# A change to a kernel

A Trainium2 kernel in raw Bass. Each change is traced through the code before it is run; then its result is given, and at the end why.

## The inputs

From the reference program:

~~~python
D_MODEL = 1024
BATCH = 1
SEQ = 4096
DEPTH = 1
CHUNK = 64
N_MIXERS = 4
HEAD_DIM = 64
W_MIX = D_MODEL
N_HEADS = W_MIX // HEAD_DIM
N_KV_HEADS = 4
KV_W = N_KV_HEADS * HEAD_DIM
SWA_WINDOW = 128
SWA_PREV_CHUNKS = SWA_WINDOW // CHUNK - 1
CHUNK_PREV = 8
REL_CLIP = 128
CONV_WIDTH = 3
N_MEM = 256
MEM_HEADS = 4
MEM_HEAD_DIM = 128
MEM_W = MEM_HEADS * MEM_HEAD_DIM
BRANCH_W = W_MIX + MEM_W
DECAY_LORA = 64
ICLR_LORA = 64
RWKV_HEADS = N_HEADS
RWKV_HEAD_DIM = HEAD_DIM
GN_EPS = 64e-5
NORM_EPS = 1e-6
NEG_INF = -1e30
P_A = 3 * W_MIX
P_B = W_MIX + 2 * KV_W
P_C = 3 * W_MIX
P_D = 3 * W_MIX + DECAY_LORA + ICLR_LORA
P_MIX = (P_A, P_B, P_C, P_D)
kernel_name = 'interleaved_chunk_causal_hybrid_trunk'
_drawn_inputs = setup_inputs
def setup_inputs(seed: int = 0) -> dict:
    key = jax.random.key(seed)
    ks = jax.random.split(key, 26)
    f32 = jnp.float32
    def nrm(k, shape, scale):
        return jax.random.normal(k, shape, f32) * scale
    n_a, n_b, n_c, n_d = _n_of(0), _n_of(1), _n_of(2), _n_of(3)
    extra = BRANCH_W + MEM_W
    return {
        'x': nrm(ks[0], (BATCH, SEQ, D_MODEL), 1.0),
        'mem': nrm(ks[1], (BATCH, N_MEM, D_MODEL), 1.0),
        'pre_norm': 1.0 + nrm(ks[2], (DEPTH, D_MODEL), 0.1),
        'post_norm': 1.0 + nrm(ks[3], (DEPTH, D_MODEL), 0.1),
        'mem_norm': 1.0 + nrm(ks[4], (DEPTH, D_MODEL), 0.1),
        'w_mem_kv': nrm(ks[5], (DEPTH, D_MODEL, 2 * MEM_W), D_MODEL ** -0.5),
        'w_out': nrm(ks[6], (DEPTH, BRANCH_W, D_MODEL), BRANCH_W ** -0.5),
        'w_in_a': nrm(ks[7], (n_a, D_MODEL, P_A + extra), D_MODEL ** -0.5),
        'conv_a': nrm(ks[8], (n_a, CONV_WIDTH, W_MIX), CONV_WIDTH ** -0.5),
        'w_in_b': nrm(ks[9], (n_b, D_MODEL, P_B + extra), D_MODEL ** -0.5),
        'sinks_b': nrm(ks[10], (n_b, N_HEADS), 1.0),
        'w_in_c': nrm(ks[11], (n_c, D_MODEL, P_C + extra), D_MODEL ** -0.5),
        'relbias_c': nrm(ks[12], (n_c, N_HEADS, 2 * REL_CLIP + 1), 0.5),
        'w_in_d': nrm(ks[13], (n_d, D_MODEL, P_D + extra), D_MODEL ** -0.5),
        'mu_d': jax.random.uniform(ks[14], (n_d, P_D), f32, 0.0, 1.0),
        'w0_d': jax.random.uniform(ks[15], (n_d, W_MIX), f32, -2.0, 4.0),
        'w2_d': nrm(ks[16], (n_d, DECAY_LORA, W_MIX), DECAY_LORA ** -0.5),
        'a0_d': nrm(ks[17], (n_d, W_MIX), 0.5),
        'a2_d': nrm(ks[18], (n_d, ICLR_LORA, W_MIX), ICLR_LORA ** -0.5),
        'kk_d': 0.85 + nrm(ks[19], (n_d, W_MIX), 0.1),
        'ka_d': 1.0 + nrm(ks[20], (n_d, W_MIX), 0.1),
        'rk_d': nrm(ks[21], (n_d, W_MIX), 0.1),
        'lnw_d': 1.0 + nrm(ks[22], (n_d, W_MIX), 0.1),
        'lnb_d': nrm(ks[23], (n_d, W_MIX), 0.02),
    }
def setup_inputs(seed=0):
    import zlib
    import numpy as np
    out = dict(_drawn_inputs(seed))
    spreads = {}
    factors = {'mem_norm': 7.083}
    for name, (base, spread) in spreads.items():
        noise = np.random.default_rng([zlib.crc32(name.encode()), seed]).standard_normal(out[name].shape)
        drawn = base * np.exp(spread * noise) if base else spread * noise
        out[name] = __import__('jax').numpy.asarray(drawn.astype(out[name].dtype))
    for name, factor in factors.items():
        out[name] = (out[name] * factor).astype(out[name].dtype)
    return out
~~~

## The kernel

This version passes the check below. Parts that the changes do not touch are left out, as marked.

~~~python
from contextlib import ExitStack
import concourse.bass as bass
from concourse import mybir
P = 128
D = 1024
SEQ = 4096
T = 512
NT = SEQ // T
SUB = T // P
KT = D // P
HK = KT // 2
CONV = 3
HALO = CONV - 1
MH = 4
HD = 128
NM = 256
MT = NM // P
BR = D + MH * HD
BT = BR // P
HALF = 512
EPS = 1e-6
SCALE = HD ** -0.5
MACROS = NT // 2
PAIRS = 20
PRODUCTS = 7
ALL_PAIRS = MACROS * PAIRS
UNITS0 = PAIRS * PRODUCTS
KINDS = ["q", "q", "m", "m"] + ["c", "u", "b", "g"] * 4
R1, R5, R6, R3, R7, R2, R4 = range(PRODUCTS)
SLOTS = 6
UNIT = 2 * HALF
KV_BLOCKS = 2 * MH
KV_AFTER = [3 * PAIRS + 10 + b for b in range(KV_BLOCKS)]
UNIT_OF = {}
KV_UNIT = {}
for _p in range(ALL_PAIRS):
    for _r in range(PRODUCTS):
        UNIT_OF[_p, _r] = len(UNIT_OF) + len(KV_UNIT)
    if _p in KV_AFTER:
        for _h in range(2):
            KV_UNIT[KV_AFTER.index(_p), _h] = len(UNIT_OF) + len(KV_UNIT)
ALL_UNITS = len(UNIT_OF) + len(KV_UNIT)
BUILT = {u: n for n, u in enumerate(sorted([u for (p, r), u in UNIT_OF.items() if p < PAIRS] + list(KV_UNIT.values())))}
LOADS = {}
for _u in range(ALL_UNITS):
    if _u not in BUILT:
        LOADS[_u] = sum(1 for v in LOADS if v % SLOTS == _u % SLOTS) + 1
def count(kinds, p):
    return sum(KINDS[n % PAIRS] in kinds for n in range(p))
def trunk(nc, x, x_t, mem, in_gains, post_g, conv, w_in, w_kv, w_out, out):
    f32 = mybir.dt.float32
    f32r = mybir.dt.float32r
    ALU = mybir.AluOpType
    ACT = mybir.ActivationFunctionType
    AX = mybir.AxisListType
    with ExitStack() as ctx:
        base = -(-nc.sbuf_base // 64) * 64
        KB = 1024
        def at(name, offset, shape, dt=f32):
            return nc.alloc_sbuf_tensor_at(name, [P] + list(shape), dt, offset=base + offset)
        def sem(name):
            return ctx.enter_context(nc.semaphore(name))
        hop_hi = at("hop_hi", 0, [PRODUCTS, HK, T], f32r)
        hop_lo = at("hop_lo", 56 * KB, [PRODUCTS, HK, T], f32r)
        slots = at("slots", 112 * KB, [SLOTS, 2, HALF], f32r)
        X_AT = 136 * KB
        x_in = at("x_in", X_AT, [2, KT, T])
        raw_b = at("raw_b", X_AT + 24 * KB, [4, HALF])
        Z_AT = 168 * KB
        zb = at("zb", Z_AT, [4, HALO + T])
        M_AT = Z_AT + 4 * (HALO + T) * 4
        mix = at("mix", M_AT, [4, T])
        raw_a = at("raw_a", M_AT, [4, HALF])
        U_AT = M_AT + 8 * KB
        s1 = at("s1", U_AT, [T])
        p5 = at("p5", U_AT + 2 * KB, [T])
        u2 = at("u2", U_AT + 4 * KB, [T])
        ut = at("ut", U_AT + 6 * KB, [2, T])
        st = at("st", U_AT + 10 * KB, [T])
        Q_AT = U_AT + 12 * KB
        sqt = at("sqt", Q_AT, [2, T])
        acc = at("acc", Q_AT + 4 * KB, [T])
        S_AT = Q_AT + 6 * KB
        st_w = at("st_w", S_AT, [2, HALF])
        C_AT = S_AT + 4 * KB
        ones = at("ones", C_AT, [P])
        ident = at("ident", C_AT + 512, [P])
        conv_w = at("conv_w", C_AT + 1024, [KT, CONV])
        z_halo = at("z_halo", C_AT + 1152, [KT, HALO])
        gains = at("gains", C_AT + 1216, [2, KT])
        eps = at("eps", C_AT + 1280, [1])
        rmax = at("rmax", C_AT + 1312, [SUB])
        nmax = at("nmax", C_AT + 1344, [SUB])
        rsum = at("rsum", C_AT + 1376, [SUB])
        rinv = at("rinv", C_AT + 1408, [SUB])
        ysq = at("ysq", C_AT + 1440, [2, 2])
        yms = at("yms", C_AT + 1472, [2])
        ysd = at("ysd", C_AT + 1504, [2])
        yrs = at("yrs", C_AT + 1536, [2])
        mem_in = at("mem_in", X_AT, [KT, NM])
        mem_hi = at("mem_hi", X_AT + 8 * KB, [KT, NM], f32r)
        mem_lo = at("mem_lo", X_AT + 16 * KB, [KT, NM], f32r)
        raw_kv = at("raw_kv", X_AT + 24 * KB, [2, HALF])
        k_hi = at("k_hi", X_AT, [MH, NM], f32r)
        k_lo = at("k_lo", X_AT + 4 * KB, [MH, NM], f32r)
        v_hi = at("v_hi", X_AT + 28 * KB, [MT, MH * HD], f32r)
        v_lo = at("v_lo", Q_AT, [MT, MH * HD], f32r)
        v_t = at("v_t", Q_AT + 4 * KB, [NM])
        wo_hi = at("wo_hi", 0, [BT, D], f32r)
        wo_lo = at("wo_lo", 48 * KB, [BT, D], f32r)
        wo_raw = at("wo_raw", 96 * KB, [4, D])
        gc_hi = at("gc_hi", 96 * KB, [KT, T], f32r)
        gc_lo = at("gc_lo", 112 * KB, [KT, T], f32r)
        gm_hi = at("gm_hi", 128 * KB, [MH, T], f32r)
        gm_lo = at("gm_lo", X_AT + 8 * KB, [MH, T], f32r)
        q_hi = at("q_hi", X_AT + 16 * KB, [T], f32r)
        q_lo = at("q_lo", X_AT + 18 * KB, [T], f32r)
        pt_hi = at("pt_hi", X_AT + 20 * KB, [MT, T], f32r)
        pt_lo = at("pt_lo", X_AT + 24 * KB, [MT, T], f32r)
        mem_raw = at("mem_raw", Z_AT, [MH, T])
        conv_raw = at("conv_raw", Z_AT + 8 * KB, [KT, P])
        q_raw = at("q_raw", Z_AT + 12 * KB, [T])
        m_raw = at("m_raw", Z_AT + 14 * KB, [T])
        probs = at("probs", Z_AT + 16 * KB, [SUB, NM])
        x_res = at("x_res", Z_AT + 20 * KB, [2, D])
        junk = at("junk", Q_AT + 4 * KB, [T])
        post_gain = at("post_gain", S_AT, [D])
        psum = ctx.enter_context(nc.psum_tensor("banks", [P, 8, HALF], f32))
        bank_a = [psum[:, 0, :], psum[:, 1, :]]
        bank_x = psum[:, 2, :]
        bank_b = psum[:, 3, :]
        token_sums = psum[:, 4, :]
        kv_out = psum[:, 5, 0:NM]
        v_turned = psum[:, 6, 0:NM]
        scores = psum[:, 4:6, :].rearrange("p a (b m) -> p (a b) m", b=2)
        probs_t = psum[:, 6:8, :]
        mem_o = psum[:, 6, :]
        w_split = nc.dram_tensor("w_split", [UNITS0, P, UNIT], f32, kind="Internal").ap()
        q_kept = nc.dram_tensor("q_kept", [MACROS, MH, 2, P, T], f32, kind="Internal").ap()
        m_kept = nc.dram_tensor("m_kept", [MACROS, MH, 2, P, T], f32, kind="Internal").ap()
        g_kept = nc.dram_tensor("g_kept", [MACROS, KT, 2, P, T], f32, kind="Internal").ap()
        consts_set = sem("consts_set")
        small_dma = sem("small_dma")
        post_dma = sem("post_dma")
        x_dma = [sem(f"x_dma{n}") for n in range(4)]
        raw_dma = sem("raw_dma")
        slot_dma = [sem(f"slot_dma{n}") for n in range(SLOTS)]
        slot_kept = [sem(f"slot_kept{n}") for n in range(SLOTS)]
        q_kept_dma = sem("q_kept_dma")
        m_kept_dma = sem("m_kept_dma")
        g_kept_dma = sem("g_kept_dma")
        mem_dma = sem("mem_dma")
        kv_dma = sem("kv_dma")
        w_sum = sem("w_sum")
        w_hi = sem("w_hi")
        w_lo = sem("w_lo")
        unit_done = sem("unit_done")
        sq_done = sem("sq_done")
        acc_done = sem("acc_done")
        sums_done = sem("sums_done")
        sd_done = sem("sd_done")
        rs_done = sem("rs_done")
        normed = sem("normed")
        t_made = sem("t_made")
        hop_hi_done = sem("hop_hi_done")
        hop_lo_done = sem("hop_lo_done")
        s1_done = sem("s1_done")
        p5_done = sem("p5_done")
        u2_done = sem("u2_done")
        c12_done = sem("c12_done")
        c22_done = sem("c22_done")
        c11_done = sem("c11_done")
        copied = sem("copied")
        silu_done = sem("silu_done")
        z_done = sem("z_done")
        halo_in = sem("halo_in")
        halo_out = sem("halo_out")
        tap2_done = sem("tap2_done")
        tap1_done = sem("tap1_done")
        tap0_done = sem("tap0_done")
        b_used = sem("b_used")
        gated = sem("gated")
        mem_hi_done = sem("mem_hi_done")
        mem_lo_done = sem("mem_lo_done")
        kv_hi_done = sem("kv_hi_done")
        kv_lo_done = sem("kv_lo_done")
        v_copied = sem("v_copied")
        v_turned_done = sem("v_turned_done")
        wo_dma = [sem(f"wo_dma{n}") for n in range(4)]
        wo_hi_done = sem("wo_hi_done")
        wo_lo_done = sem("wo_lo_done")
        conv_dma = sem("conv_dma")
        gc_hi_done = sem("gc_hi_done")
        gc_lo_done = sem("gc_lo_done")
        gm_hi_done = sem("gm_hi_done")
        gm_lo_done = sem("gm_lo_done")
        q_dma = sem("q_dma")
        m_dma = sem("m_dma")
        q_hi_done = sem("q_hi_done")
        q_lo_done = sem("q_lo_done")
        scores_done = sem("scores_done")
        rmax_done = sem("rmax_done")
        nmax_done = sem("nmax_done")
        exp_done = sem("exp_done")
        rinv_done = sem("rinv_done")
        probs_done = sem("probs_done")
        turned_done = sem("turned_done")
        pt_hi_done = sem("pt_hi_done")
        pt_lo_done = sem("pt_lo_done")
        pv_done = sem("pv_done")
        mem_gated = sem("mem_gated")
        group_done = sem("group_done")
        ysq_done = sem("ysq_done")
        yms_done = sem("yms_done")
        ysd_done = sem("ysd_done")
        yrs_done = sem("yrs_done")
        y_scaled = sem("y_scaled")
        y_final = sem("y_final")
        x_res_dma = [sem(f"x_res_dma{n}") for n in range(2)]
        out_dma = [sem(f"out_dma{n}") for n in range(2)]
        block = ctx.enter_context(nc.Block())
        Y11, Y12 = x_in[:, 0, 0:HK, :], x_in[:, 1, 0:HK, :]
        Y21, Y22 = x_in[:, 0, HK:, :], x_in[:, 1, HK:, :]
        Y_OF = [Y11, Y12, Y12, Y22, Y11, Y21, Y21]
        def flat(ap):
            return ap.rearrange("p a b -> p (a b)")
        def sums_of(tile):
            return st if tile == 1 else acc
        def raw_of(p):
            return raw_a if p < 2 else raw_b
        def unit_source(p, r):
            raw = raw_of(p)
            return [raw[:, 0, :], st_w[:, 0, :], st_w[:, 1, :], st_w[:, 0, :], st_w[:, 1, :], raw[:, 1, :], raw[:, 3, :]][r]
        def sums_before(p, r):
            return 4 * p + min(r, 4)
        def conv_group(p):
            return (p // PAIRS) * 4 + (p % PAIRS - 4) // 4
        def prefetch_steps(m):
            return (45, 55, 58), (66, 76, 79)
        @block.sync
        def _(sp):
            def load_raw(p):
                sp.dma_start(flat(raw_of(p)), w_in[p]).then_inc(raw_dma, 16)
            def load_x(n, m):
                tile, half = n % 2, n // 2
                sp.dma_start(x_in[:, tile, half * HK:(half + 1) * HK, :],
                             x_t[2 * m + tile][:, half * HK:(half + 1) * HK, :]).then_inc(x_dma[n], 16)
            def load_unit(u, kept):
                slot = u % SLOTS
                sp.wait_ge(unit_done, u - SLOTS + 1)
                sp.dma_start(flat(slots[:, slot, :, :].bitcast(f32)), w_split[kept]).then_inc(slot_dma[slot], 16)
            load_x(0, 0)
            load_x(2, 0)
            load_raw(0)
            load_x(1, 0)
            load_x(3, 0)
            for u in range(UNITS0):
                p, r = divmod(u, PRODUCTS)
                slot = u % SLOTS
                sp.wait_ge(w_lo, u + 1)
                sp.dma_start(w_split[u], flat(slots[:, slot, :, :].bitcast(f32))).then_inc(slot_kept[slot], 16)
                if r == R4 and p + 1 < PAIRS:
                    if p + 1 == 2:
                        sp.wait_ge(hop_lo_done, R3 + 1)
                    load_raw(p + 1)
                if (p, r) == (3, R4):
                    sp.wait_ge(hop_lo_done, PRODUCTS)
                    for n in range(3):
                        load_x(n, 1)
            load_x(3, 1)
            for n in range(SLOTS):
                sp.wait_ge(slot_kept[n], 16 * len(range(n, UNITS0, SLOTS)))
            for m in range(1, MACROS):
                for i in range(PAIRS):
                    p = m * PAIRS + i
                    for r in range(PRODUCTS):
                        load_unit(UNIT_OF[p, r], i * PRODUCTS + r)
                    if i == 3:
                        sp.wait_ge(hop_lo_done, (m + 1) * PRODUCTS)
                        if m + 1 < MACROS:
                            for n in range(4):
                                load_x(n, m + 1)
                        else:
                            sp.dma_start(mem_in[:], mem).then_inc(mem_dma, 16)
                            sp.dma_start(flat(raw_kv[:]), w_kv[0]).then_inc(kv_dma, 16)
                    if p in KV_AFTER and p != KV_AFTER[-1]:
                        b = KV_AFTER.index(p) + 1
                        sp.wait_ge(w_lo, UNITS0 + 2 * b)
                        sp.dma_start(flat(raw_kv[:]), w_kv[b]).then_inc(kv_dma, 16)
            def load_wo(k):
                if k >= 4:
                    sp.wait_ge(wo_lo_done, k - 3)
                sp.dma_start(wo_raw[:, k % 4, :], w_out[k]).then_inc(wo_dma[k % 4], 16)
            def load_q(n):
                t, h = divmod(n, MH)
                if n:
                    sp.wait_ge(q_lo_done, n)
                sp.dma_start(q_raw[:], q_kept[t // 2, h, t % 2]).then_inc(q_dma, 16)
            def load_m(n):
                t, h = divmod(n, MH)
                if n:
                    sp.wait_ge(mem_gated, n)
                sp.dma_start(m_raw[:], m_kept[t // 2, h, t % 2]).then_inc(m_dma, 16)
            def load_conv(n):
                t, s = divmod(n, SUB)
                if n:
                    sp.wait_ge(gc_lo_done, n)
                src = g_kept[t // 2, :, t % 2, :, s * P:(s + 1) * P].rearrange("j p n -> p j n")
                sp.dma_start(conv_raw[:], src).then_inc(conv_dma, 16)
            sp.wait_ge(unit_done, ALL_UNITS)
            load_wo(0)
            load_wo(1)
            sp.wait_ge(g_kept_dma, 16 * 4 * MACROS)
            sp.wait_ge(q_kept_dma, 16 * 2 * MACROS)
            sp.wait_ge(m_kept_dma, 16 * 2 * MACROS)
            load_q(0)
            load_m(0)
            load_wo(2)
            load_wo(3)
            load_conv(0)
            for step in range(-8, 8 * NT):
                if -8 <= step < -4:
                    load_wo(4 + 2 * (step + 8))
                    load_wo(5 + 2 * (step + 8))
                if step % 2 == 0 and (step + 10) // 2 < NT * MH:
                    load_q((step + 10) // 2)
                if step % 2 and (step + 9) // 2 < NT * MH:
                    load_m((step + 9) // 2)
                if -3 <= step < 0:
                    load_conv(step + 4)
                if step >= 0 and step % 2 == 0 and 4 + step // 2 < NT * SUB:
                    load_conv(4 + step // 2)
        @block.gpsimd
        def _(pool):
            pool.dma_start(gains[:], in_gains).then_inc(small_dma, 16)
            pool.dma_start(conv_w[:], conv).then_inc(small_dma, 16)
            pool.memset(ones[:], 1.0).then_inc(consts_set, 1)
            pool.memset(eps[:], EPS).then_inc(consts_set, 1)
            pool.memset(z_halo[:], 0.0).then_inc(consts_set, 1)
            pool.memset(ident[:], 0.0).then_inc(consts_set, 1)
            pool.wait_ge(consts_set, 4)
            pool.affine_select(out=ident[:], in_=ident[:], compare_op=ALU.not_equal, fill=1.0, base=0,
                               pattern=[[-1, P]], channel_multiplier=1).then_inc(consts_set, 1)
            def kept_as(kept, m, f):
                return kept[m, 2 * f:2 * f + 2].rearrange("f t p n -> p (f t) n")
            for p in range(ALL_PAIRS):
                m, i = divmod(p, PAIRS)
                kind = KINDS[i]
                if kind == "q":
                    pool.wait_ge(c12_done, p + 1)
                    pool.wait_ge(c22_done, p + 1)
                    pool.wait_ge(c11_done, p + 1)
                    pool.wait_ge(copied, count("qc", p) + 1)
                    pool.dma_start(kept_as(q_kept, m, i), zb[:, :, HALO:]).then_inc(q_kept_dma, 16)
                if kind == "m":
                    pool.wait_ge(silu_done, 4 * (count("mg", p) + 1))
                    pool.dma_start(kept_as(m_kept, m, i - 2), mix[:]).then_inc(m_kept_dma, 16)
                if kind == "g":
                    pool.wait_ge(gated, 4 * (count("g", p) + 1))
                    pool.dma_start(kept_as(g_kept, m, (i - 4) // 4), mix[:]).then_inc(g_kept_dma, 16)
            pool.wait_ge(w_lo, UNITS0)
            pool.dma_start(post_gain[:], post_g).then_inc(post_dma, 16)
            def load_residual(n):
                if n >= 2:
                    pool.wait_ge(out_dma[n % 2], 16 * (n // 2))
                pool.dma_start(x_res[:, n % 2, :], x[n * P:(n + 1) * P, :]).then_inc(x_res_dma[n % 2], 16)
            pool.wait_ge(gated, 4 * 4 * MACROS)
            load_residual(0)
            load_residual(1)
            for n in range(NT * SUB):
                pool.wait_ge(y_final, 2 * n + 2)
                pool.dma_start(out[n * P:(n + 1) * P, :], x_res[:, n % 2, :]).then_inc(out_dma[n % 2], 16)
                if n + 2 < NT * SUB:
                    load_residual(n + 2)
            for n in range(2):
                pool.wait_ge(out_dma[n], 16 * NT * SUB // 2)
        @block.scalar
        def _(act):
            def square(tile, k):
                src = x_in[:, tile % 2, k, :] if tile < NT else None
                act.wait_ge(x_dma[tile % 2 + 2 * (k // HK)], 16 * (tile // 2 + 1))
                if k == 0:
                    if tile > 1:
                        act.wait_ge(normed, tile * KT)
                    nc.scalar.activation(sums_of(tile)[:], src, ACT.Square).then_inc(sq_done, 1)
                else:
                    if tile * (KT - 1) + k > 2:
                        act.wait_ge(acc_done, tile * (KT - 1) + k - 2)
                    nc.scalar.activation(sqt[:, k % 2, :], src, ACT.Square).then_inc(sq_done, 1)
            def root(tile, n=T):
                act.wait_ge(sums_done, tile + 1)
                nc.scalar.activation(sums_of(tile)[:, 0:n], token_sums[:, 0:n], ACT.Sqrt, scale=1.0 / D,
                                     bias=eps[:]).then_inc(sd_done, 1)
            def build_hi(u, src):
                slot = u % SLOTS
                if u >= SLOTS:
                    act.wait_ge(unit_done, u - SLOTS + 1)
                    if u < UNITS0:
                        act.wait_ge(slot_kept[slot], 16 * (u // SLOTS))
                nc.scalar.activation(slots[:, slot, 0, :], src, ACT.Copy).then_inc(w_hi, 1)
            def unit_hi(u):
                p, r = divmod(u, PRODUCTS)
                if r in (R1, R2, R4):
                    act.wait_ge(raw_dma, 16 * (p + 1))
                else:
                    act.wait_ge(w_sum, sums_before(p, r))
                build_hi(u, unit_source(p, r))
            def kv_hi(b, half):
                act.wait_ge(kv_dma, 16 * (b + 1))
                build_hi(KV_UNIT[b, half], raw_kv[:, half, :])
            def operand_hi(m, r):
                if m:
                    act.wait_ge(unit_done, UNIT_OF[m * PAIRS - 1, r] + 1)
                if r == R1:
                    act.wait_ge(normed, m * 2 * KT + HK)
                elif r == R5:
                    act.wait_ge(t_made, 4 * m + 1)
                elif r == R6:
                    act.wait_ge(t_made, 4 * m + 2)
                elif r == R3:
                    act.wait_ge(normed, (m + 1) * 2 * KT)
                elif r == R7:
                    act.wait_ge(t_made, 4 * m + 3)
                elif r == R4:
                    act.wait_ge(t_made, 4 * m + 4)
                nc.scalar.activation(hop_hi[:, r, :, :], Y_OF[r], ACT.Copy).then_inc(hop_hi_done, 1)
            def evacuate(p, r):
                m, i = divmod(p, PAIRS)
                kind, a = KINDS[i], bank_a[p % 2]
                if r in (R1, R5, R6, R4):
                    act.wait_ge(unit_done, UNIT_OF[p, r] + 1)
                if r == R1:
                    if p:
                        act.wait_ge(c11_done, p)
                    nc.scalar.activation(s1[:], a, ACT.Copy).then_inc(s1_done, 1)
                elif r == R5:
                    if p:
                        act.wait_ge(c22_done, p)
                    nc.scalar.activation(p5[:], bank_x, ACT.Copy).then_inc(p5_done, 1)
                elif r == R6:
                    if p:
                        act.wait_ge(c12_done, p)
                    nc.scalar.activation(u2[:], a, ACT.Copy).then_inc(u2_done, 1)
                elif r == R4 and kind in "qc":
                    if kind == "c":
                        act.wait_ge(q_kept_dma, 16 * 2 * (m + 1))
                        if conv_group(p):
                            act.wait_ge(tap0_done, 4 * conv_group(p))
                            act.wait_ge(halo_out, 2 * conv_group(p))
                    elif i:
                        act.wait_ge(q_kept_dma, 16 * (2 * m + 1))
                    elif m:
                        act.wait_ge(tap0_done, 4 * 4 * m)
                        act.wait_ge(halo_out, 2 * 4 * m)
                    nc.scalar.activation(zb[:, 2, HALO:], a, ACT.Copy).then_inc(copied, 1)
                if kind in "mg" and r in (R3, R7, R2, R4):
                    n = 4 * count("mg", p)
                    if kind == "m":
                        if r == R3:
                            if i == 2 and m:
                                act.wait_ge(g_kept_dma, 16 * 4 * m)
                            elif i == 2:
                                act.wait_ge(w_lo, 2 * PRODUCTS)
                            else:
                                act.wait_ge(m_kept_dma, 16 * (2 * m + 1))
                    if r == R3:
                        act.wait_ge(c12_done, p + 1)
                        dst, src = (ut if kind == "g" else mix)[:, 0 if kind == "g" else 1, :], ut[:, 0, :]
                    elif r == R7:
                        act.wait_ge(c22_done, p + 1)
                        dst, src = (ut if kind == "g" else mix)[:, 1 if kind == "g" else 3, :], ut[:, 1, :]
                    elif r == R2:
                        act.wait_ge(c11_done, p + 1)
                        dst, src = (ut if kind == "g" else mix)[:, 0, :], ut[:, 0, :]
                    elif kind == "g":
                        if conv_group(p):
                            act.wait_ge(gated, 4 * conv_group(p))
                        dst, src = st[:], a
                    else:
                        dst, src = mix[:, 2, :], a
                    nc.scalar.activation(dst, src, ACT.Silu).then_inc(silu_done, 1)
            def keys_values(b, part):
                act.wait_ge(unit_done, KV_UNIT[b, 1] + 1)
                if b < MH:
                    if part == 0:
                        nc.scalar.activation(k_hi[:, b, :], kv_out, ACT.Copy).then_inc(kv_hi_done, 1)
                elif part == 0:
                    if b > MH:
                        act.wait_ge(v_turned_done, b - MH)
                    nc.scalar.activation(v_t[:], kv_out, ACT.Copy).then_inc(v_copied, 1)
                else:
                    act.wait_ge(v_turned_done, b - MH + 1)
                    nc.scalar.activation(v_hi[:, :, (b - MH) * HD:(b - MH + 1) * HD],
                                         v_turned.rearrange("p (a d) -> p a d", a=MT), ACT.Copy).then_inc(kv_hi_done, 1)
            for k in range(KT):
                square(0, k)
            unit_hi(0)
            act.wait_ge(consts_set, 5)
            root(0)
            for k in range(KT):
                square(1, k)
            operand_hi(0, R1)
            unit_hi(1)
            root(1)
            unit_hi(2)
            operand_hi(0, R5)
            unit_hi(3)
            operand_hi(0, R6)
            unit_hi(4)
            operand_hi(0, R3)
            unit_hi(5)
            for r in (R7, R2, R4):
                operand_hi(0, r)
            for p in range(ALL_PAIRS):
                m, i = divmod(p, PAIRS)
                for r in range(PRODUCTS):
                    step = i * PRODUCTS + r
                    evacuate(p, r)
                    if m == 0 and step + SLOTS < UNITS0:
                        unit_hi(step + SLOTS)
                    if m == 0 and step >= UNITS0 - HK:
                        square(3, step - UNITS0 + KT)
                    if m and m + 1 < MACROS and i == PAIRS - 1:
                        operand_hi(m + 1, r)
                    if m + 1 < MACROS:
                        for half, (squares, sums, norms) in enumerate(prefetch_steps(m)):
                            tile = 2 * (m + 1) + half
                            if 0 <= step - squares < (HK if m == 0 and half else KT):
                                square(tile, step - squares)
                            if step == sums + 1 and not (m == 0 and half):
                                root(tile)
                    else:
                        if 45 <= step < 45 + KT:
                            k = step - 45
                            act.wait_ge(mem_dma, 16)
                            if k == 0:
                                act.wait_ge(normed, NT * KT)
                                nc.scalar.activation(acc[:, 0:NM], mem_in[:, k, :], ACT.Square).then_inc(sq_done, 1)
                            else:
                                act.wait_ge(acc_done, NT * (KT - 1) + k - 2)
                                nc.scalar.activation(sqt[:, k % 2, 0:NM], mem_in[:, k, :], ACT.Square).then_inc(sq_done, 1)
                        if step == 56:
                            root(NT, NM)
                        if step == 62:
                            act.wait_ge(normed, NT * KT + KT)
                            act.wait_ge(hop_lo_done, MACROS * PRODUCTS)
                            nc.scalar.activation(mem_hi[:], mem_in[:], ACT.Copy).then_inc(mem_hi_done, 1)
                    if p in KV_AFTER and r in (R5, R6):
                        kv_hi(KV_AFTER.index(p), r - R5)
                    if p - 1 in KV_AFTER and r in (R1, R6):
                        keys_values(KV_AFTER.index(p - 1), (r == R6) * 1)
                if p == PAIRS - 1:
                    operand_hi(1, R1)
                    root(3)
                    for r in (R5, R6, R3, R7, R2, R4):
                        operand_hi(1, r)
            def wo_split(k):
                act.wait_ge(wo_dma[k % 4], 16 * (k // 4 + 1))
                nc.scalar.activation(wo_hi[:, k, :], wo_raw[:, k % 4, :], ACT.Copy).then_inc(wo_hi_done, 1)
            def query(n):
                act.wait_ge(q_dma, 16 * (n + 1))
                if n:
                    act.wait_ge(scores_done, n)
                nc.scalar.activation(q_hi[:], q_raw[:], ACT.Copy).then_inc(q_hi_done, 1)
            def soften(n):
                act.wait_ge(nmax_done, n + 1)
                if n:
                    act.wait_ge(turned_done, n)
                for s in range(SUB):
                    nc.scalar.activation(probs[:, s, :], scores[:, s, :], ACT.Exp, scale=SCALE, bias=nmax[:, s:s + 1],
                                         accum_out=rsum[:, s:s + 1]).then_inc(exp_done, 1)
            def turned(n):
                act.wait_ge(turned_done, n + 1)
                if n:
                    act.wait_ge(pv_done, n)
                nc.scalar.activation(flat(pt_hi[:]), flat(probs_t), ACT.Copy).then_inc(pt_hi_done, 1)
            def group_free(n):
                if n >= SUB:
                    act.wait_ge(group_done, 2 * (n - SUB) + 2)
            def conv_split(n):
                s = n % SUB
                act.wait_ge(conv_dma, 16 * (n + 1))
                group_free(n)
                if n == 0:
                    act.wait_ge(wo_lo_done, BT)
                nc.scalar.activation(gc_hi[:, :, s * P:(s + 1) * P], conv_raw[:], ACT.Copy).then_inc(gc_hi_done, 1)
            def mem_split(n):
                s = n % SUB
                act.wait_ge(mem_gated, (n // SUB + 1) * MH)
                group_free(n)
                nc.scalar.activation(gm_hi[:, :, s * P:(s + 1) * P], mem_raw[:, :, s * P:(s + 1) * P],
                                     ACT.Copy).then_inc(gm_hi_done, 1)
            def squares_of(n, half):
                act.wait_ge(group_done, 2 * n + half + 1)
                if 2 * n + half:
                    act.wait_ge(ysq_done, 2 * n + half)
                if n >= 2:
                    act.wait_ge(yrs_done, n - 1)
                nc.scalar.activation(junk[:], psum[:, (2 * n + half) % 4, :], ACT.Square,
                                     accum_out=ysq[:, n % 2, half:half + 1]).then_inc(ysq_done, 1)
            def deviation(n):
                act.wait_ge(yms_done, n + 1)
                act.wait_ge(ysq_done, 2 * n + 2)
                nc.scalar.activation(ysd[:, n % 2:n % 2 + 1], ysq[:, n % 2, 1:2], ACT.Sqrt, scale=1.0 / D,
                                     bias=yms[:, n % 2:n % 2 + 1]).then_inc(ysd_done, 1)
# ... lines 606 to 635 left out
        def _(dve):
            def add_square(tile, k, n=T):
                dve.wait_ge(sq_done, tile * KT + k + 1)
                if k > 1:
                    dve.wait_ge(acc_done, tile * (KT - 1) + k - 1)
                dst = sums_of(tile)[:, 0:n]
                nc.vector.tensor_tensor(dst, sqt[:, k % 2, 0:n], dst, ALU.add).then_inc(acc_done, 1)
            def inverse(tile, n=T):
                dve.wait_ge(sd_done, tile + 1)
                dst = sums_of(tile)[:, 0:n]
                nc.vector.reciprocal(dst, dst).then_inc(rs_done, 1)
            def norm(tile, k):
                dve.wait_ge(rs_done, tile + 1)
                row = x_in[:, tile % 2, k, :]
                nc.vector.scalar_tensor_tensor(out=row, in0=row, scalar=gains[:, 0, k:k + 1], in1=sums_of(tile)[:],
                                               op0=ALU.mult, op1=ALU.mult).then_inc(normed, 1)
            def token_sum(m, n):
# ... lines 653 to 655 left out
                elif n == 1:
                    dve.wait_ge(normed, (m + 1) * 2 * KT)
                    dve.wait_ge(hop_lo_done, m * PRODUCTS + R5 + 1)
                    dst, a, b = Y12, Y22, Y12
                elif n == 2:
                    dve.wait_ge(t_made, 4 * m + 2)
                    dst, a, b = Y11, Y12, Y11
                else:
                    dve.wait_ge(hop_lo_done, m * PRODUCTS + R2 + 1)
                    dst, a, b = Y21, Y21, Y12
                nc.vector.tensor_tensor(dst, a, b, ALU.subtract).then_inc(t_made, 1)
            def operand_lo(m, r):
                dve.wait_ge(hop_hi_done, m * PRODUCTS + r + 1)
                nc.vector.tensor_tensor(hop_lo[:, r, :, :], Y_OF[r], hop_hi[:, r, :, :].bitcast(f32),
                                        ALU.subtract).then_inc(hop_lo_done, 1)
            def weight_sum(p, r):
                raw = raw_of(p)
                dve.wait_ge(raw_dma, 16 * (p + 1))
                u = p * PRODUCTS + r
                if r == R5:
                    if p:
                        dve.wait_ge(w_lo, u - R5 - PRODUCTS + R3 + 1)
                    args = st_w[:, 0, :], raw[:, 2, :], raw[:, 3, :], ALU.add
                elif r == R6:
                    dve.wait_ge(w_sum, sums_before(p, R5))
                    args = st_w[:, 1, :], st_w[:, 0, :], raw[:, 0, :], ALU.subtract
                elif r == R3:
                    dve.wait_ge(w_lo, u - R3 + R5 + 1)
                    dve.wait_ge(w_sum, sums_before(p, R6))
                    args = st_w[:, 0, :], raw[:, 1, :], st_w[:, 1, :], ALU.subtract
                else:
                    dve.wait_ge(w_lo, u - R7 + R6 + 1)
                    args = st_w[:, 1, :], raw[:, 0, :], raw[:, 2, :], ALU.subtract
                nc.vector.tensor_tensor(*args).then_inc(w_sum, 1)
            def unit_lo(u):
                p, r = divmod(u, PRODUCTS)
                slot = u % SLOTS
                dve.wait_ge(w_hi, u + 1)
                nc.vector.tensor_tensor(slots[:, slot, 1, :], unit_source(p, r), slots[:, slot, 0, :].bitcast(f32),
                                        ALU.subtract).then_inc(w_lo, 1)
            def build(u):
                if u < UNITS0:
                    p, r = divmod(u + 1, PRODUCTS)
                    if r in (R5, R6, R3, R7) and u + 1 < UNITS0:
                        weight_sum(p, r)
                    unit_lo(u)
            def kv_lo(b, half):
                u = KV_UNIT[b, half]
                dve.wait_ge(w_hi, BUILT[u] + 1)
                nc.vector.tensor_tensor(slots[:, u % SLOTS, 1, :], raw_kv[:, half, :],
                                        slots[:, u % SLOTS, 0, :].bitcast(f32), ALU.subtract).then_inc(w_lo, 1)
            def keys_values(b):
                dve.wait_ge(kv_hi_done, b + 1)
                if b < MH:
                    nc.vector.tensor_tensor(k_lo[:, b, :], kv_out, k_hi[:, b, :].bitcast(f32),
                                            ALU.subtract).then_inc(kv_lo_done, 1)
                else:
                    cols = slice((b - MH) * HD, (b - MH + 1) * HD)
                    nc.vector.tensor_tensor(v_lo[:, :, cols], v_turned.rearrange("p (a d) -> p a d", a=MT),
                                            v_hi[:, :, cols].bitcast(f32), ALU.subtract).then_inc(kv_lo_done, 1)
            OF = {R3: 1, R7: 3, R2: 0, R4: 2}
            ORDER = {R3: 1, R7: 2, R2: 3, R4: 4}
            def add(p, r):
                m, i = divmod(p, PAIRS)
                kind = KINDS[i]
                n = OF[r]
# ... lines 722 to 744 left out
                else:
                    slot = 1 if r == R7 else 0
                    dst = ut[:, slot, :]
                    if kind == "m" or (KINDS[i - 1] == "m" and r != R2):
                        done_before = 4 * count("mg", p) + ({R3: -1, R7: -2, R2: 1}[r])
# ... lines 750 to 768 left out
            def use(p, r):
                m, i = divmod(p, PAIRS)
                kind, n, group = KINDS[i], OF[r], conv_group(p)
                if kind not in "ubg":
# ... lines 773 to 858 left out
            for p in range(ALL_PAIRS):
                m, i = divmod(p, PAIRS)
                kind = KINDS[i]
                for r in range(PRODUCTS):
                    step = i * PRODUCTS + r
                    if r in (R3, R7, R2):
                        add(p, r)
# ... lines 866 to 876 left out
                    if m == 0:
                        build(step + SLOTS)
                    if m == 0 and step > UNITS0 - HK:
                        add_square(3, step - UNITS0 + KT - 1)
                    if m and m + 1 < MACROS and i == PAIRS - 1:
                        if r:
                            operand_lo(m + 1, r - 1)
# ... lines 884 to 926 left out
                    if p - 1 in KV_AFTER and r == R3:
                        keys_values(KV_AFTER.index(p - 1))
                if p == PAIRS - 1:
                    add_square(3, KT - 1)
                    operand_lo(1, R1)
# ... lines 932 to 947 left out
            def wo_split(k):
                dve.wait_ge(wo_hi_done, k + 1)
                nc.vector.tensor_tensor(wo_lo[:, k, :], wo_raw[:, k % 4, :], wo_hi[:, k, :].bitcast(f32),
                                        ALU.subtract).then_inc(wo_lo_done, 1)
            def query(n):
                dve.wait_ge(q_hi_done, n + 1)
                nc.vector.tensor_tensor(q_lo[:], q_raw[:], q_hi[:].bitcast(f32), ALU.subtract).then_inc(q_lo_done, 1)
# ... lines 955 to 967 left out
            def turned(n):
                dve.wait_ge(pt_hi_done, n + 1)
                nc.vector.tensor_tensor(flat(pt_lo[:]), flat(probs_t), flat(pt_hi[:]).bitcast(f32),
                                        ALU.subtract).then_inc(pt_lo_done, 1)
            def gate(n):
                t, h = divmod(n, MH)
                dve.wait_ge(pv_done, n + 1)
                dve.wait_ge(m_dma, 16 * (n + 1))
                if t:
                    dve.wait_ge(gm_lo_done, t * SUB)
                nc.vector.tensor_tensor(mem_raw[:, h, :], mem_o, m_raw[:], ALU.mult).then_inc(mem_gated, 1)
            def mem_split(n):
                s = n % SUB
                dve.wait_ge(gm_hi_done, n + 1)
                cols = slice(s * P, (s + 1) * P)
                nc.vector.tensor_tensor(gm_lo[:, :, cols], mem_raw[:, :, cols], gm_hi[:, :, cols].bitcast(f32),
                                        ALU.subtract).then_inc(gm_lo_done, 1)
            def conv_split(n):
                s = n % SUB
                dve.wait_ge(gc_hi_done, n + 1)
                cols = slice(s * P, (s + 1) * P)
                nc.vector.tensor_tensor(gc_lo[:, :, cols], conv_raw[:], gc_hi[:, :, cols].bitcast(f32),
                                        ALU.subtract).then_inc(gc_lo_done, 1)
            def mean_square(n):
                dve.wait_ge(ysq_done, 2 * n + 1)
                if n >= 2:
                    dve.wait_ge(ysd_done, n - 1)
                nc.vector.tensor_scalar(yms[:, n % 2:n % 2 + 1], ysq[:, n % 2, 0:1], 1.0 / D, EPS, ALU.mult,
                                        ALU.add).then_inc(yms_done, 1)
# ... lines 997 to 1043 left out
        def _(pe):
            def product(dst, left, right, first, last):
                (a, b), (c, d) = left, right
                nc.tensor.matmul(dst, a, c, start=first, stop=False, skip_group_check=True)
                nc.tensor.matmul(dst, a, d, start=False, stop=False, skip_group_check=True)
                return nc.tensor.matmul(dst, b, c, start=False, stop=last, skip_group_check=True)
            def sum_tokens(tile, n=T):
                pe.wait_ge(acc_done, (tile + 1) * (KT - 1))
                if tile:
                    pe.wait_ge(sd_done, tile)
                nc.tensor.matmul(token_sums[:, 0:n], ones[:], sums_of(tile)[:, 0:n], start=True,
                                 stop=True).then_inc(sums_done, 1)
            def unit(u):
                return slots[:, u % SLOTS, 0, :], slots[:, u % SLOTS, 1, :]
            def unit_ready(u):
                if u in BUILT:
                    pe.wait_ge(w_lo, BUILT[u] + 1)
                else:
                    pe.wait_ge(slot_dma[u % SLOTS], 16 * LOADS[u])
            def bank_read(p):
                kind = KINDS[p % PAIRS]
                if kind in "qc":
                    pe.wait_ge(copied, count("qc", p) + 1)
                elif kind in "mg":
                    pe.wait_ge(silu_done, 4 * (count("mg", p) + 1))
                else:
                    pe.wait_ge(z_done if kind == "u" else b_used, 4 * (conv_group(p) + 1))
            def multiply(p, r):
                m, i = divmod(p, PAIRS)
                dst = {R5: bank_x, R3: bank_x, R2: bank_b}.get(r, bank_a[p % 2])
                u = UNIT_OF[p, r]
                unit_ready(u)
                if i == 0:
                    pe.wait_ge(hop_lo_done, m * PRODUCTS + r + 1)
                if r == R1 and p >= 2:
                    bank_read(p - 2)
# ... lines 1080 to 1110 left out
            def turn_values(b):
                pe.wait_ge(v_copied, b - MH + 1)
                if b > MH:
                    pe.wait_ge(kv_lo_done, b)
                for a in range(MT):
                    op = nc.tensor.transpose(v_turned[:, a * HD:(a + 1) * HD], v_t[:, a * P:(a + 1) * P], ident[:])
                op.then_inc(v_turned_done, 1)
            pe.wait_ge(consts_set, 5)
            sum_tokens(0)
            for p in range(ALL_PAIRS):
                m, i = divmod(p, PAIRS)
                for r in range(PRODUCTS):
                    step = i * PRODUCTS + r
                    multiply(p, r)
                    if p == 0 and r == R1:
                        sum_tokens(1)
                    if p == PAIRS and r == R1:
                        sum_tokens(3)
                    if m + 1 < MACROS:
# ... lines 1130 to 1138 left out
            def score(n):
                h = n % MH
                pe.wait_ge(q_lo_done, n + 1)
                if n:
                    pe.wait_ge(exp_done, n * SUB)
                keys = [a[:, h, :] for a in (k_hi, k_lo)]
                for s in range(SUB):
                    op = product(scores[:, s, :], [a[:, s * P:(s + 1) * P] for a in (q_hi, q_lo)], keys, True, True)
                op.then_inc(scores_done, 1)
            def turn(n):
                pe.wait_ge(probs_done, (n + 1) * SUB)
                if n:
                    pe.wait_ge(mem_gated, n)
                for s in range(SUB):
                    for a in range(MT):
                        op = nc.tensor.transpose(probs_t[:, a, s * P:(s + 1) * P], probs[:, s, a * P:(a + 1) * P], ident[:])
                op.then_inc(turned_done, 1)
            def weigh(n):
                h = n % MH
                pe.wait_ge(pt_lo_done, n + 1)
                for a in range(MT):
                    values = [u[:, a, h * HD:(h + 1) * HD] for u in (v_hi, v_lo)]
                    op = product(mem_o, values, [u[:, a, :] for u in (pt_hi, pt_lo)], a == 0, a == MT - 1)
                op.then_inc(pv_done, 1)
# ... lines 1163 to 1190 left out
def kernel(**inputs):
# ... lines 1192 to 1198 left out
    def columns(w, col):
        return w[:, col:col + P].reshape(2, HK, P, P).transpose(2, 0, 1, 3).reshape(P, 2, HALF)
    def pair(col):
        return np.stack([columns(w_in, col), columns(w_in, col + P)], axis=1).reshape(P, 4 * HALF)
# ... lines 1203 to 1218 left out
    for name, a in ins.items():
        arrays[f"in_{name}"] = np.ascontiguousarray(a)
        args.append(nc.dram_tensor(f"in_{name}", list(a.shape), mybir.dt.from_np(a.dtype), kind="ExternalInput").ap())
    out = nc.dram_tensor("out_x", [SEQ, D], mybir.dt.float32, kind="ExternalOutput").ap()
# ... lines 1223 to 1226 left out
~~~

## The check

Each version is built for the chip and then run in the instruction-level simulator with its race detector on. The run must end, and the outputs must be finite and agree with the reference within bounds. A version can fail by a data race, a semaphore race, a deadlock, NaN or inf, wrong values, a read of memory that it has not written, or a refusal by the build. The simulator fills memory that was never written with NaN and refuses most reads of bytes that still belong to an earlier tile.

## Change 1, to the kernel above

~~~diff
--- before.py
+++ after.py
@@ -256,10 +256,8 @@
             load_x(3, 0)
             for u in range(UNITS0):
                 p, r = divmod(u, PRODUCTS)
-                slot = u % SLOTS
-                sp.wait_ge(w_lo, u + 1)
-                sp.dma_start(w_split[u], flat(slots[:, slot, :, :].bitcast(f32))).then_inc(slot_kept[slot], 16)
                 if r == R4 and p + 1 < PAIRS:
+                    sp.wait_ge(w_lo, u + 1)
                     if p + 1 == 2:
                         sp.wait_ge(hop_lo_done, R3 + 1)
                     load_raw(p + 1)
@@ -267,6 +265,8 @@
                     sp.wait_ge(hop_lo_done, PRODUCTS)
                     for n in range(3):
                         load_x(n, 1)
+            sp.wait_ge(w_lo, UNITS0)
+            sp.wait_ge(raw_dma, 16 * PAIRS)
             load_x(3, 1)
             for n in range(SLOTS):
                 sp.wait_ge(slot_kept[n], 16 * len(range(n, UNITS0, SLOTS)))
@@ -341,11 +341,19 @@
             pool.wait_ge(consts_set, 4)
             pool.affine_select(out=ident[:], in_=ident[:], compare_op=ALU.not_equal, fill=1.0, base=0,
                                pattern=[[-1, P]], channel_multiplier=1).then_inc(consts_set, 1)
+            def keep_units(p):
+                for r in range(PRODUCTS):
+                    u = p * PRODUCTS + r
+                    pool.wait_ge(w_lo, u + 1)
+                    pool.dma_start(w_split[u], flat(slots[:, u % SLOTS, :, :].bitcast(f32))).then_inc(slot_kept[u % SLOTS], 16)
             def kept_as(kept, m, f):
                 return kept[m, 2 * f:2 * f + 2].rearrange("f t p n -> p (f t) n")
+            keep_units(0)
             for p in range(ALL_PAIRS):
                 m, i = divmod(p, PAIRS)
                 kind = KINDS[i]
+                if p + 1 < PAIRS:
+                    keep_units(p + 1)
                 if kind == "q":
                     pool.wait_ge(c12_done, p + 1)
                     pool.wait_ge(c22_done, p + 1)
~~~

### Trace

1. The diff, hunk by hunk.
   - Hunk 1: SP loses the 140 stores `w_split[u]` <- `slots` with their `wait_ge(w_lo, u + 1)`. That wait survives only under `r == R4 and p + 1 < PAIRS`.
   - Hunk 2: SP gains `wait_ge(w_lo, UNITS0)` and `wait_ge(raw_dma, 16 * PAIRS)` before `load_x(3, 1)`.
   - Hunk 3: gpsimd gains `keep_units(p)`, seven stores per pair that wait on `w_lo` and increment `slot_kept[u % SLOTS]`. It is called for pair 0 before the loop, and for p+1 at the head of trip p.

2. Does `load_raw` still wait for the old raw data to be consumed? At (p, R4), u = 7p+6, so SP waits for `w_lo` 7p+7.
   - First trip: `w_lo` 7, then raw 1 goes into `raw_a`. Middle, p=9: `w_lo` 70. Last, p=18: `w_lo` 133.
   - `w_lo` comes from DVE alone. Each `unit_lo` waits `w_hi >= u+1`, so ACT's reads of `raw` have ended, and the weight sums feeding those units have ended as well.
   - The dropped intermediate waits were weaker values of the same count. The order is kept.
   - Only one raw load is in flight at a time: `w_lo` 7p+7 needs units that waited `raw_dma` 16(p+1).

3. Is the `x_in` reload still covered? At (3, R4), p+1 = 4, so the `w_lo` 28 wait runs, followed by `wait_ge(hop_lo_done, PRODUCTS)` as before. `load_x` 0..2 fill bytes 0–24 KiB of `x_in`. `load_x(3, 1)` fills 24–32 KiB, which is `raw_b`. At p=19 the inner `if` is false, so the old `w_lo` 140 wait would be missing; the new `sp.wait_ge(w_lo, UNITS0)` supplies it. `raw_dma` reaches 16·20 = 320 because all twenty loads precede it on SP. `raw_b` is free at that point.

4. Are the new stores legal? Source `slots[:, slot, :, :]` bitcast to f32 and flattened is [128, 1024]; destination `w_split[u]` is [128, 1024] f32. No cast and no PSUM operand. Each partition moves one 4 KiB run, so about 128 descriptors a side, which is small. The Trainium skill's DMA page has GpSimd issue plain copies through the software generator, so the engine suits them. `keep_units` waits `w_lo >= u+1`, which covers both planes: DVE wrote the low plane, having waited on ACT's high plane through `w_hi`.

5. Can a slot be overwritten while its store still reads? `build_hi(u)` for u >= 6 waits `slot_kept[slot] >= 16 * (u // SLOTS)`. Unit 6 waits 16 (store 0), unit 13 waits 32 on slot 1 (stores 1 and 7), unit 139 waits 16·23 on slot 1 (last of them store 133). KV units and loads of later macros come after SP has waited for every `slot_kept` total, or after those loads. The first later load is behind the loop `for n in range(SLOTS): sp.wait_ge(slot_kept[n], ...)`.

6. Can two stores in flight share a semaphore and make a wait ambiguous? The skill's DMA page warns that a count of 16 is only safe per in-flight slot. Store u+6 waits `w_lo` u+7, whose high plane waited for `slot_kept` of store u to be full. So each `slot_kept[n]` has one DMA in flight. The same totals order `w_split` reads after writes, whichever queue stored.

7. Does pool's strict order close a cycle? At trip p pool stores units up to 7p+13, then waits for pair p's result.
   - Unit 7p+13 is built by ACT and DVE at step 7p+7, in pair p+1 at r=0. So any wait on store p's DMA must lie after that step.
   - p=0: store 0 needs `w_lo` 14 (unit 13, step 7). `evacuate(1, R4)` waits `q_kept_dma` 16 at step 13. Later, so it can be met. A DVE `add(1, R3)` would come no earlier than step 10.
   - p=1: store 1 needs unit 20 (step 14); `evacuate(4, R4)` needs 32 at step 34. Fine.
   - p=2: store 2 needs `w_lo` 28 (unit 27, step 21) and `silu_done` 4 (step 20). `evacuate(3, R3)` waits `m_kept_dma` 16 at step 24. Three steps of margin.
   - p=7 (g): store needs unit 62, step 56. The next convolution's `u` pair is p=9, steps 63 on.

8. The opposite direction: can unit building stall on pool while pool waits for a pair? With pool held at store p, units through 7p+13 have been stored, so ACT can build through 7p+19, at step 7p+13. Unit 7p+20 at step 7p+14 needs store 7p+14, after store p.
   - q and m: the store needs `copied` or `silu_done` from `evacuate(p, R4)`, step 7p+6, a whole pair earlier.
   - g: the store needs `gated` 4·(count+1). Its ACT input is the silu at step 7p+6; it must be multiplied by DVE before pair p+2. The calls to `use` are left out, so their placement is not settled by printed lines. However, `ut`, `st` and the next `u` pair at p+2 all point to consumption near pair p itself.
   - p=18: `keep_units(19)` waits `w_lo` 140, unit 139 at step 133, (19, r=0). Unit 139 needs store 133, issued inside the same `keep_units(19)` once `w_lo` is 134. For p=19 no further units are kept.

9. The start: pool finishes `consts_set` first, then `keep_units(0)`. Units 0..5 are built before the loop; unit 6 at step 0 waits `slot_kept[0]` 16, from store 0 at `w_lo` 1. PE and ACT wait only for `consts_set` 5, issued before. No circle here.

10. Does SP run ahead dangerously? After `load_x(3, 1)` it blocks on the `slot_kept` totals; ACT's `square(3, k)` for k=4..7 at steps 136–139 waits `x_dma[3]` 32, issued after `w_lo` 140 at step 133. It can be met. `post_gain` over `st_w` still waits `w_lo` 140.

11. Weighing: every removed wait has a surviving or new counterpart. The riskiest new access is pool's read of a slot between rebuilds, closed by `act.wait_ge(slot_kept[slot], 16 * (u // SLOTS))`. The remaining doubt is a hang through the unprinted placement of `use`, where about a pair of slack appears. A pass is forecast.

Verdict before the run: it passes the check (chance of passing: 89 in 100).

### Result

The version passed the check. It also gave the right result on a Trainium2 chip.

## Why change 1 passed

A near version failed with a data race:

~~~text
RaceCondition: Single-core race (core 0)
WRITE(x_in_52) without proper synchronization with prior op WRITE(raw_b_53) that updates raw_dma to 320, but this WRITE only waited on raw_dma >= 304. Both are SDMA packets (numbered per (queue, engine) ring, over the whole run, in the order their producers registered them): prior is packets on HWDGE queue of SP (qSPDynamicHW) engines 0,1,2,3,4,5,6,7,8,9,10,11,12,13,14,15 (#26 on engine 0); current is packets on HWDGE queue of SP (qSPDynamicHW) engines 0,1,2,3,4,5,6,7,8,9,10,11,12,13,14,15 (#27 on engine 0): same ring (engine 0), but no packet from #26 up to (not including) #27 carries DMB or  [cut]
[cut]
~~~

From that version to this one:

~~~diff
--- before.py
+++ after.py
@@ -266,4 +266,6 @@
                     for n in range(3):
                         load_x(n, 1)
+            sp.wait_ge(w_lo, UNITS0)
+            sp.wait_ge(raw_dma, 16 * PAIRS)
             load_x(3, 1)
             for n in range(SLOTS):
~~~

The easiest place to break was the reload of `raw_b`. `raw_b` lies at `X_AT + 24 * KB`, and `load_x(3, 1)` fills tile 1, half 1 of `x_in`, bytes 24–32 KiB: the same 8 KiB that `load_raw(19)` fills.

In the kernel before the change `sp.wait_ge(w_lo, u + 1)` ran for every unit, so SP waited for `w_lo` 140 at u = 139. The change keeps that wait only under `p + 1 < PAIRS`; its last value is 133, at p = 18. The near version therefore reached `load_x(3, 1)` having observed only pair 18's raw load, 16·19 = 304. Its message says exactly that: the write to `x_in` waited for `raw_dma >= 304`, the earlier write to `raw_b` brings it to 320.

The lines that differ are `sp.wait_ge(w_lo, UNITS0)` and `sp.wait_ge(raw_dma, 16 * PAIRS)`. The second closes the named write-after-write pair directly. The first reaches the same count through `w_lo` 140, as the kernel before the change did, because DVE's `weight_sum` for pair 19 waits for `raw_dma` 320; it also holds back the reload until ACT and DVE have finished with the last raw data. Either line alone: not run.

The rule comes from the Trainium skill's DMA page, and the message agrees: DMAs on one ring start in order but their writes are not ordered by that; the ordering that a kernel author has is the full completion semaphore.

The trace in hindsight. The forecast was right. Step 3 decided it: it placed `load_x(3, 1)` on `raw_b`, noticed the lost wait for `w_lo` 140 at p = 19, and closed it with the new line; 16·20 = 320 recounts. Step 11 nevertheless named the pool's slot read as riskiest; the near version has the same read, and the printed part of its message does not name it.

Step 9, "PE and ACT wait only for `consts_set` 5", is false as worded: ACT also waits `x_dma`, `raw_dma`, `w_sum` and `normed`, and PE waits `acc_done`. None of these closes a circle.

Step 8 left the placement of `use` open, because those lines are left out, and leaned on a guess for the "g" pairs. The pass settles that no hang arises in the run made.

To carry over. When per-unit DMA stores move to another queue, list every later transfer that relied on the waits issued with them, above all the last trip's, and check that a load reusing those bytes still waits for the earlier load's full semaphore count and for its readers.
